# A change to a kernel

A Trainium2 kernel in Tile. Each change is traced through the code before it is run; then its result is given, and at the end why.

## The inputs

From the reference program:

~~~python
D_MODEL = 1024
BATCH = 1
SEQ = 2048
DEPTH = 1
CHUNK = 64
D_MIX = D_MODEL
LRU_WIDTH = D_MIX // 2
LRU_HEADS = 8
LRU_HEAD_DIM = LRU_WIDTH // LRU_HEADS
CONV_WIDTH = 4
LRU_C = 8.0
POOL_WIDTH = D_MIX - LRU_WIDTH
POOL_WINDOWS = (2, 4, 8, 16)
POOL_GROUPS = len(POOL_WINDOWS)
POOL_GROUP_DIM = POOL_WIDTH // POOL_GROUPS
D_IN = 2 * LRU_WIDTH + POOL_WIDTH
D_FF = ((8 * D_MODEL // 3 + 255) // 256) * 256
EPS = 1e-6
kernel_name = "hybrid_rglru_multiscale_pool_swiglu"
_first_inputs = setup_inputs
_narrow_inputs = setup_inputs
~~~

The reference program's inputs, by name, type and shape:

~~~text
x: float32 [1, 2048, 1024]
norm_mix_g: float32 [1, 1024]
w_in: float32 [1, 1024, 1536]
conv_w: float32 [1, 4, 512]
conv_b: float32 [1, 512]
gate_a_w: float32 [1, 8, 64, 64]
gate_a_b: float32 [1, 512]
gate_x_w: float32 [1, 8, 64, 64]
gate_x_b: float32 [1, 512]
lru_lambda: float32 [1, 512]
pool_w: float32 [1, 4, 128, 128]
pool_b: float32 [1, 512]
pool_scale: float32 [1, 512]
norm_lru_g: float32 [1, 512]
norm_pool_g: float32 [1, 512]
w_out: float32 [1, 1024, 1024]
norm_ffn_g: float32 [1, 1024]
ffn_w1: float32 [1, 1024, 2816]
ffn_w3: float32 [1, 1024, 2816]
ffn_w2: float32 [1, 2816, 1024]
final_norm_g: float32 [1024]
~~~

## The kernel

This version passes the check below.

~~~python
from contextlib import ExitStack
import numpy as np
import concourse.bass as bass
import concourse.tile as tile
from concourse import mybir
from concourse._compat import with_exitstack
F32 = mybir.dt.float32
F32R = mybir.dt.float32r
I32 = mybir.dt.int32
AF = mybir.ActivationFunctionType
ALU = mybir.AluOpType
PSUM = bass.MemoryType.PSUM
DRAM = bass.MemoryType.DRAM
P = 128
S = 2048
D = 1024
KC = D // P
W = 512
NB = W // P
NF = 22
T = 512
NCH = S // T
NH = 2
NP = NF // 2
WINDOWS = (2, 4, 8, 16)
EPS = 1e-6
N_BIG = {"x": 4, "r": 2, "m": 6, "o": 5}
N_T2 = {"up": 4, "tm": 2, "e": 2, "nr": 2, "r1": 1, "sx": 2, "sm": 3, "so": 3, "s": 4, "f": 5}
N_WSP, N_RAW = 4, 6
AHEAD = 400
FIRST = 1500
WARM = 9
GATES = 0
RSQRT_MAGIC = 1597463007.0
ON = {
    "w": "VP",
    "xc": "VPPV",
    "decay": "VAVA",
    "input": "PVPV",
    "gate": "PVVP",
    "norm": "VPVV",
    "sq_lru": "VPVV", "sq_pool": "PPVV", "sq_h1": "PVPPPVPP",
}
LAST = (
    (1, 0, T, "PPVPVPVV", (0, 1, 2, 3, 4, 6)),
    (0, 0, T // 2, "PPPPPPVV", (2, 5)),
    (0, T // 2, T, "PVVVVVVV", (2, 5)),
)
NOT_LAST = tuple((t, 0, T, "PPPPPPPP", (0, 2, 3, 5, 6)) for t in (1, 0))
SUM_AT = {("u", 1): (0, 7, 0), ("u", 2): (1, 8, 6), ("u", 3): (2, 9, 6), ("o", 1): (3, 7, 4)}
ORDER = "x1 m0 u1 x2 o0 x3 m1 u2 m2 u3 m3 o1 o2 H o3"
VEC = {}
_n = 0
for _name, _cols in (("g_mix", 8), ("conv_w", 16), ("conv_b", 4), ("ba", 4), ("bx", 4),
                     ("lam", 4), ("pool_b", 4), ("pool_s", 4), ("g_y", 8),
                     ("g_ffn", 8), ("g_out", 8)):
    VEC[_name] = (_n, _cols)
    _n += _cols
NV = _n
@with_exitstack
def trunk(ctx: ExitStack, tc: tile.TileContext, xT, w_io, w13, w2, gates, pool_w, w_inT, vecs,
          consts, outT):
    nc = tc.nc
    const = ctx.enter_context(tc.tile_pool(name="const", bufs=1))
    dram = ctx.enter_context(tc.tile_pool(name="dram", bufs=1, space=DRAM))
    vec = const.tile([P, NV], F32, name="vec")
    nc.sync.dma_start(vec, vecs)
    cst = const.tile([P, P + 16], F32, name="cst")
    ident = cst[:, 0:P]
    invc = cst[:, P:P + 16]
    ones = const.tile([P, 1], F32, name="ones")
    nc.vector.memset(ones, 1.0)
    warm = const.tile([P, 1], F32, name="warm")
    nc.scalar.activation(warm, ones, AF.Copy)
    def v(name, i=None):
        a, n = VEC[name]
        return vec[:, a:a + n] if i is None else vec[:, a + i:a + i + 1]
    hb = const.tile([P, 8], F32, name="hb")
    nc.vector.tensor_scalar(hb[:, 0:4], v("ba"), 0.5, None, ALU.mult)
    nc.vector.tensor_scalar(hb[:, 4:8], v("bx"), 0.5, None, ALU.mult)
    bs = const.tile([P, 4], F32, name="bs")
    nc.vector.tensor_tensor(bs, v("pool_b"), v("pool_s"), ALU.mult)
    def softplus_neg(lam):
        n = [0]
        def t(dt=F32):
            n[0] += 1
            return const.tile([P, 4], dt, name=f"sp{n[0]}", tag="sp", bufs=8)
        def ts(in0, s1, s2, o0, o1=None, dt=F32):
            o = t(dt)
            if o1 is None:
                nc.vector.tensor_scalar(o, in0, s1, None, o0)
            else:
                nc.vector.tensor_scalar(o, in0, s1, s2, o0, o1)
            return o
        def stt(in0, s, in1, o0, o1):
            o = t()
            nc.vector.scalar_tensor_tensor(o, in0, s, in1, o0, o1)
            return o
        neg = ts(lam, -1.0, None, ALU.mult)
        ab = t()
        nc.vector.tensor_tensor(ab, lam, neg, ALU.max)
        y = ts(ab, 80.0, -1.0, ALU.min, ALU.mult)
        magic = 12582912.0 + 127.0
        zn = ts(y, 1.4426950408889634, magic, ALU.mult, ALU.add)
        nf = ts(zn, magic, None, ALU.subtract)
        f = stt(nf, -0.693359375, y, ALU.mult, ALU.add)
        f = stt(nf, 2.12194440e-4, f, ALU.mult, ALU.add)
        coef = [1.0 / 5040, 1.0 / 720, 1.0 / 120, 1.0 / 24, 1.0 / 6, 0.5, 1.0, 1.0]
        p = ts(f, coef[0], coef[1], ALU.mult, ALU.add)
        for c in coef[2:]:
            q = t()
            nc.vector.tensor_tensor(q, p, f, ALU.mult)
            p = ts(q, c, None, ALU.add)
        pw = t(I32)
        nc.vector.tensor_scalar(pw, zn.bitcast(I32), 23, None, ALU.logical_shift_left)
        z = t()
        nc.vector.tensor_tensor(z, p, pw.bitcast(F32), ALU.mult)
        den = ts(z, 2.0, None, ALU.add)
        rec = t()
        nc.vector.reciprocal(rec, den)
        q = t()
        nc.vector.tensor_tensor(q, z, rec, ALU.mult)
        q2 = t()
        nc.vector.tensor_tensor(q2, q, q, ALU.mult)
        ks = [1.0 / k for k in (17, 15, 13, 11, 9, 7, 5, 3, 1)]
        p = ts(q2, ks[0], ks[1], ALU.mult, ALU.add)
        for c in ks[2:]:
            m = t()
            nc.vector.tensor_tensor(m, p, q2, ALU.mult)
            p = ts(m, c, None, ALU.add)
        l1p = stt(p, 2.0, q, ALU.mult, ALU.mult)
        return stt(neg, 0.0, l1p, ALU.max, ALU.add)
    h1_d = dram.tile([NCH, 2, P, NB, T], F32, name="h1_d")
    wp_d = dram.tile([NB, P, KC, P], F32, name="wp_d")
    h2_d = dram.tile([NCH, 2, P, NB, T], F32, name="h2_d")
    cio_d = dram.tile([20, 2, P, 2, W], F32, name="cio_d")
    c13_d = dram.tile([NP, 2, 7, P, 2, W], F32, name="c13_d")
    c2_d = dram.tile([NP, 7, P, 2, W], F32, name="c2_d")
    pool = ctx.enter_context(tc.tile_pool(name="pool", bufs=1))
    psum = ctx.enter_context(tc.tile_pool(name="psum", bufs=1, space=PSUM))
    def big(name, tag, dt=F32):
        return pool.tile([P, NB, T], dt, name=name, tag="big_" + tag, bufs=N_BIG[tag])
    def t2(name, tag, shape=(P, T), dt=F32):
        return pool.tile(list(shape), dt, name=name, tag="t2_" + tag, bufs=N_T2[tag])
    def wsp(name, shape):
        return pool.tile(list(shape), F32R, name=name, tag="wsp", bufs=N_WSP)
    n_kept = [0]
    def kept(cache):
        n_kept[0] += 1
        if n_kept[0] % 7 in (1, 3, 5):
            parts = []
            for i in range(2):
                t = pool.tile([P, W], F32, name="w_kept", tag="raw", bufs=N_RAW)
                nc.sync.dma_start(t, cache[:, i])
                parts.append(t.bitcast(F32R))
            return parts
        t = pool.tile([P, 2, W], F32, name="w_kept2", tag="wsp", bufs=N_WSP)
        nc.sync.dma_start(t, cache)
        t = t.bitcast(F32R)
        return t[:, 0], t[:, 1]
    def split_kept(src, cache, prepare=AHEAD, eng=None):
        w_ = wsp("w_hl", (P, 2, W))
        with tc.high_priority(prepare):
            split(w_[:, 0], w_[:, 1], src, eng)
        nc.sync.dma_start(cache, w_.bitcast(F32))
        return w_[:, 0], w_[:, 1]
    def load_raw(src, shape):
        raw = pool.tile(list(shape), F32, name="raw", tag="raw", bufs=N_RAW)
        nc.sync.dma_start(raw, src)
        return raw
    def bank(name):
        return psum.tile([P, T], F32, name=name, tag="mm", bufs=4)
    def bank_x(name, tag):
        return psum.tile([P, T], F32, name=name, tag="ps_" + tag, bufs=2)
    def small(name, n, dt=F32, **kw):
        return pool.tile([P, n], dt, name=name, **{"bufs": 2, **kw})
    def eng(what, i):
        return {"V": nc.vector, "P": nc.gpsimd}[ON[what][i % len(ON[what])]]
    def copy_a(out, in_):
        return nc.scalar.activation(out, in_, AF.Copy)
    def issue_after(later, earlier):
        tc.add_manual_dep(later.ins, earlier.ins.name, mybir.DependencyInfo(
            mybir.DependencyClass.NoSync, mybir.DependencyReason.DATA), reason="issue order")
    def split(hi, lo, src, eng=None):
        copy_a(hi, src)
        (eng or nc.vector).tensor_tensor(lo, src, hi.bitcast(F32), ALU.subtract)
    def mm3(ps, wh, wl, xh, xl, first, last, **kw):
        i = nc.tensor.matmul(ps, wh, xh, start=first, stop=False, **kw)
        nc.tensor.matmul(ps, wh, xl, start=False, stop=False, **kw)
        nc.tensor.matmul(ps, wl, xh, start=False, stop=last, **kw)
        return i
    last_nr = {}
    def norm_factor(ssq, width, tag="nr", ahead=0):
        with tc.high_priority(ahead):
            return spread(norm_root(ssq, width), tag)
    def norm_root(ssq, width):
        nt = ssq.shape[1] // P
        cols = bank_x("cols", "n")
        for t in range(nt):
            last_nr["sum"] = nc.tensor.matmul(cols[:, t:t + 1], ssq[:, t * P:(t + 1) * P], ones,
                                            start=(t == 0), stop=(t == nt - 1), skip_group_check=True)
            if t == 0:
                last_nr["first"] = last_nr["sum"]
        m = small("nr_m", nt, tag="nr_s", bufs=8)
        nc.vector.tensor_scalar(m, cols[:, 0:nt], 1.0 / width, EPS, ALU.mult, ALU.add)
        yi = small("nr_i", nt, I32, tag="nr_s", bufs=8)
        nc.vector.tensor_scalar(yi, m.bitcast(I32), -0.5, RSQRT_MAGIC, ALU.mult, ALU.add)
        y = yi.bitcast(F32)
        for k in range(3):
            a = small(f"nr_a{k}", nt, tag="nr_s", bufs=8)
            nc.vector.scalar_tensor_tensor(a, y, -0.5, y, ALU.mult, ALU.mult)
            b = small(f"nr_b{k}", nt, tag="nr_s", bufs=8)
            nc.vector.tensor_tensor(b, a, m, ALU.mult)
            y2 = small(f"nr_y{k}", nt, tag="nr_s", bufs=8)
            last_nr["root"] = nc.vector.scalar_tensor_tensor(y2, b, 1.5, y, ALU.add, ALU.mult)
            y = y2
        return y
    def spread(y, tag="nr"):
        nt = y.shape[1]
        bc = bank_x("bc", "n")
        for t in range(nt):
            last_nr["spread"] = nc.tensor.matmul(
                bc[:, t * P:(t + 1) * P], y[:, t:t + 1].broadcast_to([P, P]), ident,
                start=(t == 0), stop=(t == nt - 1), skip_group_check=True)
        r = t2("r", tag)[:, 0:nt * P]
        copy_a(r, bc[:, 0:nt * P])
        return r
    def add_sq(total, y, tag, eng):
        sq = t2("sq", tag)[:, 0:y.shape[1]]
        nc.scalar.activation(sq, y, AF.Square)
        if total is None:
            return sq
        eng.tensor_tensor(total, total, sq, ALU.add)
        return total
    gw = []
    def gate_weights():
        for i in range(2):
            raw = load_raw(gates[:, i * T:(i + 1) * T], (P, T))
            gw.append((t2("g_hi", "s", dt=F32R), t2("g_lo", "s", dt=F32R)))
            split(*gw[i], raw)
    def fold_pool(gi):
        maps = load_raw(pool_w, (P, NB, P))
        for h in range(2):
            wt = load_raw(w_inT[gi, :, NB * h:NB * (h + 1)], (P, NB, P))
            ps = bank_x("ps_w", "g")
            for k in range(NB):
                nc.tensor.matmul(ps[:, k * P:(k + 1) * P], wt[:, k], maps[:, gi],
                                 start=(k == 0), stop=(k == NB - 1), skip_group_check=True)
            w = t2("w_pool", "f", (P, NB, P))
            copy_a(w, ps.rearrange("p (k m) -> p k m", k=NB))
            nc.sync.dma_start(wp_d[gi, :, NB * h:NB * (h + 1)], w)
    state = {}
    lru_sum = {}
    def x_stage(c):
        parts, raws = [], []
        for h in range(2):
            x = big("x_raw", "r")
            if c == 0:
                for k in range(NB):
                    nc.scalar.dma_start(x[:, k], xT[c, h, :, k])
                if h == 0:
                    w0.extend(first_weights())
                    nc.sync.dma_start(cst, consts)
            else:
                nc.sync.dma_start(x, xT[c, h])
            raws.append(x)
        for h, x in enumerate(raws):
            xh, xl = big("x_hi", "x", F32R), big("x_lo", "x", F32R)
            for k in range(NB):
                g = v("g_mix", NB * h + k)
                with tc.high_priority(0 if c else AHEAD):
                    nc.scalar.activation(xh[:, k], x[:, k], AF.Copy, scale=g)
                    nc.vector.scalar_tensor_tensor(xl[:, k], x[:, k], g, xh[:, k].bitcast(F32),
                                                   ALU.mult, ALU.subtract)
            parts.append((xh, xl))
        total = None
        for h, x in enumerate(raws):
            for k in range(NB):
                with tc.high_priority(0 if c else FIRST):
                    total = add_sq(total, x[:, k], "sx" if c or total is None else ("sm", "so")[k % 2],
                                   nc.gpsimd if c else nc.vector)
        return norm_factor(total, D, "r1", 0 if c else FIRST), parts
    split_before = set()
    def weights(blk):
        if blk in split_before:
            return [kept(cio_d[blk, h]) for h in range(2)]
        split_before.add(blk)
        src = wp_d[blk - 8] if 8 <= blk < 12 else w_io[blk if blk < 8 else blk - 4]
        raw = [load_raw(src[:, NB * h:NB * (h + 1)], (P, NB, P)) for h in range(2)]
        return [split_kept(raw[h].rearrange("p k m -> p (k m)"), cio_d[blk, h], FIRST, eng("w", blk))
                for h in range(2)]
    unstored = []
    def first_weights():
        raw = {(h, b): load_raw(w_io[b, :, NB * h:NB * (h + 1)], (P, NB, P)) for h in range(2) for b in range(2)}
        ws = [[], []]
        for (h, b), r in raw.items():
            w_ = wsp("w_hl", (P, 2, W))
            with tc.high_priority(FIRST):
                split(w_[:, 0], w_[:, 1], r.rearrange("p k m -> p (k m)"))
            unstored.append((cio_d[b, h], w_))
            ws[b].append((w_[:, 0], w_[:, 1]))
        split_before.update((0, 1))
        return ws
    def project(blk0, nblk, parts, evacuate, at=None, first=False, stage=None):
        for i in range(nblk):
            if first and i == 3:
                gate_weights()
            if first and i == 7:
                for gi in range(NB):
                    fold_pool(gi)
            if first and i < 2:
                if i == 0:
                    side = [bank("ps"), bank("ps")]
                    for k in range(KC):
                        xh, xl = parts[k // NB]
                        col = slice(k % NB * P, k % NB * P + P)
                        for ps, ws in zip(side, w0):
                            wh, wl = ws[k // NB]
                            mm3(ps, wh[:, col], wl[:, col], xh[:, k % NB], xl[:, k % NB], k == 0, k == KC - 1)
                        if k % NB == NB - 1:
                            for _ in range(2):
                                cache, w_ = unstored.pop(0)
                                nc.sync.dma_start(cache, w_.bitcast(F32))
                with tc.high_priority(AHEAD):
                    evacuate(i, side[i])
                continue
            ws = weights(blk0 + i)
            ps = bank("ps")
            for k in range(KC):
                xh, xl = parts[k // NB]
                wh, wl = ws[k // NB]
                col = slice(k % NB * P, k % NB * P + P)
                i_ = mm3(ps, wh[:, col], wl[:, col], xh[:, k % NB], xl[:, k % NB], k == 0, k == KC - 1)
                if (i, k) == at:
                    issue_after(i_, last_nr["spread"])
                if SUM_AT.get(stage, (0,))[1:] == (i, k):
                    issue_after(lru_sum[SUM_AT[stage][0]], i_)
            with tc.high_priority(AHEAD):
                evacuate(i, ps)
    def u_stage(c, r1, parts):
        ul = big("u_l", "m")
        ug = big("u_g", "m")
        up = []
        def evacuate(blk, ps):
            if blk < 4:
                nc.vector.tensor_tensor(ul[:, blk], ps, r1, ALU.mult)
            elif blk < 8:
                nc.vector.tensor_tensor(ug[:, blk - 4], ps, r1, ALU.mult)
            else:
                gi = blk - 8
                u = t2(f"u_p{gi}", "up", (P, 16 + T))
                if c == 0:
                    nc.vector.memset(u[:, 0:16], 0.0)
                else:
                    nc.vector.tensor_copy(u[:, 0:16], state["halo_p", gi])
                nc.vector.tensor_tensor(u[:, 16:], ps, r1, ALU.mult)
                hl = small(f"hal_p{gi}", 16)
                nc.vector.tensor_copy(hl, u[:, T:T + 16])
                state["halo_p", gi] = hl
                up.append(u)
        project(0, 12, parts, evacuate, None if c else (3, 5), c == 0, ("u", c))
        return ul, ug, up
    def mixers(c, ul, ug, up):
        xc, t0, t1 = big("xc", "r" if c == NCH - 1 else "m"), big("t0", "m"), big("t1", "m")
        halo = state.get("halo_l")
        for b in range(NB):
            x, u = xc[:, b], ul[:, b]
            def tap(k):
                return v("conv_w", 4 * k + b)
            nc.vector.tensor_scalar(x, u, tap(3), v("conv_b", b), ALU.mult, ALU.add)
            for d in range(1, 4):
                nc.vector.scalar_tensor_tensor(x[:, d:], u[:, 0:T - d], tap(3 - d), x[:, d:],
                                               ALU.mult, ALU.add)
                if halo is not None:
                    nc.vector.scalar_tensor_tensor(x[:, 0:d], halo[:, 3 * b + 3 - d:3 * b + 3],
                                                   tap(3 - d), x[:, 0:d], ALU.mult, ALU.add)
            for gate, t in ((0, t0), (1, t1)):
                if gate == 0:
                    xh, xl = t2("xc_hi", "sm", dt=F32R), t2("xc_lo", "f", dt=F32R)
                    with tc.high_priority(AHEAD):
                        split(xh, xl, x, eng("xc", b))
                ps = bank_x("ps_g", "g")
                gh, gl = gw[gate]
                with tc.high_priority(GATES):
                    mm3(ps, gh[:, b * P:(b + 1) * P], gl[:, b * P:(b + 1) * P], xh, xl, True, True)
                nc.scalar.activation(t[:, b], ps, AF.Tanh, bias=hb[:, 4 * gate + b:4 * gate + b + 1], scale=0.5)
        hl = small("hal_l", 12)
        nc.vector.tensor_copy(hl.rearrange("p (b k) -> p b k", b=NB), ul[:, :, T - 3:])
        state["halo_l"] = hl
        for b in range(NB):
            d = t0[:, b]
            th = t2("th", "e")
            nc.scalar.activation(th, d, AF.Tanh, bias=sp2[:, b:b + 1], scale=sp2[:, b:b + 1])
            nc.scalar.activation(d, d, AF.Exp, bias=nsp4[:, b:b + 1], scale=nsp4[:, b:b + 1])
            nc.vector.scalar_tensor_tensor(d, d, 1.0, th, ALU.add, ALU.mult)
        for b in range(NB):
            d, ti, x = t0[:, b], t1[:, b], xc[:, b]
            m = t2("m", "e")
            nc.vector.scalar_tensor_tensor(m, d, 2.0, d, ALU.subtract, ALU.mult)
            nc.vector.tensor_scalar(m, m, -1.0, 1e-12, ALU.mult, ALU.max)
            nc.scalar.activation(m, m, AF.Sqrt, scale=0.25)
            if ON["decay"][b] == "A":
                nc.scalar.activation(d, d, AF.Copy, bias=1.0, scale=-1.0)
            else:
                nc.vector.tensor_scalar(d, d, -1.0, 1.0, ALU.mult, ALU.add)
            nc.vector.scalar_tensor_tensor(ti, ti, 1.0, x, ALU.add, ALU.mult)
            eng("input", b).tensor_tensor(ti, ti, m, ALU.mult)
            init = 0.0 if c == 0 else state["h", b]
            nc.vector.tensor_tensor_scan(x, d, ti, init, ALU.mult, ALU.add)
            hs = small(f"hs{b}", 1)
            nc.vector.tensor_copy(hs, x[:, T - 1:T])
            state["h", b] = hs
        for b in range(NB):
            nc.scalar.activation(ug[:, b], ug[:, b], AF.Gelu_apprx_tanh)
            eng("gate", b).tensor_tensor(ug[:, b], xc[:, b], ug[:, b], ALU.mult)
        yp = big("y_p", "r" if c == NCH - 1 else "m")
        for gi, w in enumerate(WINDOWS):
            u = up[gi]
            step, lo, cur = 1, 16 - (w - 1), u
            while step < w:
                nxt = t2("win", "tm", (P, 16 + T))
                a = lo + 2 * step - 1
                nc.gpsimd.tensor_tensor(nxt[:, a:], cur[:, a:], cur[:, a - step:16 + T - step], ALU.add)
                cur = nxt
                step *= 2
            pl = t2("pl", "sx")
            nc.vector.scalar_tensor_tensor(pl, cur[:, 16:], 1.0 / w, u[:, 16:], ALU.mult, ALU.subtract)
            if c == 0:
                first = small("first", 16)
                nc.vector.tensor_tensor(first[:, 0:w], cur[:, 16:16 + w], invc[:, 0:w], ALU.mult)
                nc.vector.tensor_tensor(pl[:, 0:w], first[:, 0:w], u[:, 16:16 + w], ALU.subtract)
            nc.scalar.activation(yp[:, gi], pl, AF.Identity, bias=bs[:, gi:gi + 1], scale=v("pool_s", gi))
        for y in (ug, yp):
            total = None
            for b in range(NB):
                total = add_sq(total, y[:, b], "sm", eng("sq_lru" if y is ug else "sq_pool", b))
            r = norm_factor(total, W, "nr", FIRST)
            if y is ug:
                lru_sum[c] = last_nr["first"]
            for b in range(NB):
                (eng("norm", b) if y is ug else nc.vector).tensor_tensor(y[:, b], y[:, b], r, ALU.mult)
        return ug, yp
    def y_split(ys):
        parts = []
        for grp, y in enumerate(ys):
            yh, yl = big("y_hi", "o", F32R), big("y_lo", "o", F32R)
            for b in range(NB):
                g = v("g_y", grp * NB + b)
                with tc.high_priority(FIRST):
                    nc.scalar.activation(yh[:, b], y[:, b], AF.Copy, scale=g)
                    nc.vector.scalar_tensor_tensor(yl[:, b], y[:, b], g, yh[:, b].bitcast(F32),
                                                   ALU.mult, ALU.subtract)
            parts.append((yh, yl))
        return parts
    def out_stage(c, parts):
        if c == NCH - 2:
            tiles = [big("h1", "x"), big("h1", "x")]
        else:
            tiles = [big("h1", "o")] + [t2("h1", "f").unsqueeze(1) for _ in range(NB)]
        hs, parts_of = [], []
        for x in tiles:
            n = x.shape[1]
            h, k = divmod(len(hs), NB)
            nc.sync.dma_start(x, xT[c, h, :, k:k + n])
            parts_of.append((x, h, k, n))
            hs += [x[:, i] for i in range(n)]
        total = [None]
        def evacuate(dc, ps):
            nc.vector.tensor_tensor(hs[dc], ps, hs[dc], ALU.add)
            total[0] = add_sq(total[0], hs[dc], "so", eng("sq_h1", dc))
        project(12, KC, parts, evacuate, stage=("o", c))
        for x, h, k, n in parts_of:
            nc.sync.dma_start(h1_d[c, h, :, k:k + n], x)
        r2 = norm_factor(total[0], D, "nr", AHEAD)
        def scale(after=None):
            for x, h, k, n in parts_of:
                for i in range(n):
                    j = nc.vector.scalar_tensor_tensor(x[:, i], x[:, i], v("g_ffn", NB * h + k + i), r2,
                                                       ALU.mult, ALU.mult)
                    if after:
                        issue_after(j, after)
                nc.sync.dma_start(h2_d[c, h, :, k:k + n], x)
        if c < NCH - 1:
            scale()
        else:
            later.append(scale)
    def a_part(hf, i, j, kk, tag="up"):
        t = t2("a", tag)
        nc.sync.dma_start(t, h2_d[2 * hf + i, j, :, kk])
        return t
    def h_load(hf, i, j, tag):
        hi, lo = big("h_hi", tag, F32R), big("h_lo", tag)
        nc.sync.dma_start(lo, h2_d[2 * hf + i, j])
        return hi, lo
    def split_at(q, kk, src):
        split(q[0][:, kk], q[1][:, kk].bitcast(F32R), src)
    def done(q):
        return q[0], q[1].bitcast(F32R)
    def h_direct(hf, i, j, tag):
        q = h_load(hf, i, j, tag)
        for kk in range(NB):
            split_at(q, kk, q[1][:, kk])
        return done(q)
    def h_s3(hf):
        q = h_load(hf, 0, 0, "m")
        for kk in range(NB):
            a = a_part(hf, 1, 0, kk)
            nc.vector.tensor_tensor(a, q[1][:, kk], a, ALU.subtract)
            split_at(q, kk, a)
        return done(q)
    def h_s124(hf):
        q1, q2, q4 = h_load(hf, 1, 0, "x"), h_load(hf, 0, 0, "o"), h_load(hf, 0, 1, "o")
        for kk in range(NB):
            a = a_part(hf, 1, 1, kk, "up" if hf else "sm")
            nc.vector.tensor_tensor(a, q1[1][:, kk], a, ALU.add)
            split_at(q1, kk, a)
            nc.vector.tensor_tensor(a, a, q2[1][:, kk], ALU.subtract)
            split_at(q2, kk, a)
            nc.vector.tensor_tensor(a, q4[1][:, kk], a, ALU.subtract)
            split_at(q4, kk, a)
        return done(q1), done(q2), done(q4)
    def ffn1(hf, j, w, ops, s, after):
        A11, S3, A12, A22 = ops[0]
        def quarter(r, c):
            return load_raw(w13[j, w, r, c], (P, NB, P)).rearrange("p k m -> p (k m)") if hf == 0 else None
        def comb(name, a, b, tag="up"):
            if hf:
                return None
            t = t2(name, tag)
            nc.gpsimd.tensor_tensor(t, a, b, ALU.subtract)
            return t
        def product(n, ps, a, b, fresh):
            wh, wl = split_kept(b, c13_d[j, w, n]) if hf == 0 else kept(c13_d[j, w, n])
            for kk in range(NB):
                col = slice(kk * P, kk * P + P)
                mm3(ps, wh[:, col], wl[:, col], a[0][:, kk], a[1][:, kk],
                    fresh and kk == 0, kk == NB - 1, skip_group_check=True)
        X, Y = bank("ps"), bank("ps")
        b11 = quarter(0, 0)
        product(0, X, A11, b11, True)
        u2 = t2("u2", "tm")
        with tc.high_priority(AHEAD):
            copy_a(u2, X)
        yield
        b22, b12 = quarter(1, 1), quarter(0, 1)
        product(1, Y, S3, comb("t3", b22, b12, "r1"), True)
        u3 = t2("u3", "tm")
        with tc.high_priority(AHEAD):
            copy_a(u3, Y)
        yield
        b21 = quarter(1, 0)
        product(2, X, A12, b21, False)
        after(X, 0)
        yield
        t1 = comb("t1", b12, b11)
        tt2 = comb("t2_", b22, t1)
        product(3, Y, A22, comb("t4", b21, tt2, "r1"), False)
        yield
        S1, S2, S4 = ops[1]
        Z, V = bank("ps"), bank("ps")
        product(4, Z, S2, tt2, True)
        nc.vector.tensor_tensor(u2, Z, u2, ALU.add)
        after((Y, u2), 2)
        nc.gpsimd.tensor_tensor(u3, u3, u2, ALU.add)
        yield
        product(5, V, S1, t1, True)
        with tc.high_priority(AHEAD):
            nc.vector.tensor_tensor(u3, V, u3, ALU.add)
        after((u3, None), 3)
        yield
        product(6, V, S4, b22, False)
        after((V, u2), 1)
        yield
    def ffn_gate(hf, j, ops):
        s = {}
        def quarter(q):
            s[q] = t2("s", "s")
            return s[q]
        def after(C, q):
            if q == 0:
                nc.scalar.activation(quarter(0), C, AF.Silu)
                return
            if q == 3:
                nc.scalar.activation(quarter(q), C[0], AF.Silu)
                return
            last["gate"] = nc.vector.tensor_tensor(quarter(q), C[0], C[1], ALU.add)
            nc.scalar.activation(s[q], s[q], AF.Silu)
        gates_out.append(s)
        yield from ffn1(hf, j, 0, ops, s, after)
    def ffn_up(hf, j, ops, s):
        def after(C, q):
            if q == 0:
                nc.vector.tensor_tensor(s[0], C, s[0], ALU.mult)
            else:
                t = t2("c", "nr") if q == 2 else C[1] if q == 1 else C[0]
                if q != 3:
                    nc.vector.tensor_tensor(t, C[0], C[1], ALU.add)
                (nc.gpsimd if q == 3 else nc.vector).tensor_tensor(s[q], s[q], t, ALU.mult)
        list(ffn1(hf, j, 1, ops, s, after))
    def operand(src, tag="f"):
        f = t2("f_hi", tag, dt=F32R), t2("f_lo", tag, dt=F32R)
        with tc.high_priority(AHEAD):
            split(*f, src)
        return f
    def ffn2(hf, j, s, acc, G):
        def quarter(r, c):
            return load_raw(w2[j, r, c], (P, W)) if hf == 0 else None
        a11, a12, a21, a22 = (s[q] for q in range(4))
        def comb(name, a, b, tag="up"):
            if hf:
                return None
            t = t2(name, tag)
            nc.gpsimd.tensor_tensor(t, a, b, ALU.subtract)
            return t
        def product(n, banks, a, b, fresh):
            wh, wl = split_kept(b, c2_d[j, n]) if hf == 0 else kept(c2_d[j, n])
            for dp, ps in enumerate(banks):
                col = slice(P * dp, P * (dp + 1))
                mm3(ps, wh[:, col], wl[:, col], a[0], a[1], fresh, True, skip_group_check=True)
        def add(banks, dst, by):
            for dp, ps in enumerate(banks):
                if by == "V":
                    nc.vector.tensor_tensor(dst[dp], ps, dst[dp], ALU.add)
                else:
                    e = t2("e", "e")
                    copy_a(e, ps)
                    nc.gpsimd.tensor_tensor(dst[dp], dst[dp], e, ALU.add)
        def banks(name):
            return [bank_x(name, "gn"[dp % 2]) for dp in range(NB)]
        def half(op, a, b, out=None):
            out = t2("sf", "nr") if out is None else out
            with tc.high_priority(AHEAD):
                nc.vector.tensor_tensor(out, a, b, op)
            return out
        g = [G[:, dp] for dp in range(NB)]
        c11, c12, c21, c22 = acc[0][0:NB], acc[0][NB:], acc[1][0:NB], acc[1][NB:]
        Y = banks("pY")
        b22, b12 = quarter(1, 1), quarter(0, 1)
        product(0, Y, operand(half(ALU.subtract, a11, a21)), comb("t3", b22, b12, "r1"), True)
        add(Y, c22, "P" if hf else "V")
        yield
        b11 = quarter(0, 0)
        t1 = comb("t1", b12, b11)
        tt2 = comb("t2_", b22, t1)
        b21 = quarter(1, 0)
        product(1, Y, operand(a22), comb("t4", b21, tt2, "r1"), False)
        add(Y, c21, "V")
        yield
        X = banks("pX")
        product(2, X, operand(a11), b11, True)
        if j:
            add(X, g, "P" if hf else "V")
        else:
            for dp in range(NB):
                copy_a(g[dp], X[dp])
        yield
        product(3, X, operand(a12), b21, False)
        add(X, c11, "V")
        yield
        s1 = half(ALU.add, a21, a22)
        s2 = half(ALU.subtract, s1, a11)
        Z = banks("pZ")
        product(4, Z, operand(s2), tt2, True)
        add(Z, g, "P")
        yield
        V = banks("pV")
        product(5, V, operand(s1), t1, True)
        add(V, c22, "V")
        yield
        product(6, V, operand(half(ALU.subtract, a12, s2, s2)), b22, False)
        add(V, c12, "V")
        yield
    def fold(acc, G):
        for dp in range(NB):
            for c in (acc[1][dp], acc[1][NB + dp], acc[0][NB + dp]):
                nc.gpsimd.tensor_tensor(c, c, G[:, dp], ALU.add)
    def ffn2_last(hf, s, acc):
        end = hf == NH - 1
        ws = []
        for h in range(2):
            for b in range(2):
                cache = c2_d[NP - 1, 2 * h + b]
                ws.append(split_kept(load_raw(w2[NP - 1, b, h], (P, W)), cache, 0) if hf == 0
                          else kept(cache))
        f = {q: operand(s[q], tag) for q, tag in ((2, "f"), (3, "f"), (0, "up" if end else "e"),
                                                  (1, "up" if end else "f"))}
        scales = []
        for t, a, z, *how in LAST if end else NOT_LAST:
            piece = [y[:, a:z] for y in acc[t]]
            for dc, y in enumerate(piece):
                ps = bank("p2")[:, 0:z - a]
                col = slice(P * (dc % NB), P * (dc % NB + 1))
                for b in range(2):
                    wh, wl = ws[2 * (dc // NB) + b]
                    fh, fl = f[2 * t + b]
                    i = mm3(ps, wh[:, col], wl[:, col], fh[:, a:z], fl[:, a:z], b == 0, b == 1)
                    if end and (t, a, dc, b) == (0, 0, 4, 0):
                        issue_after(i, last_nr["sum"])
                nc.vector.tensor_tensor(y, ps, y, ALU.add)
            scales.append(final_norm(hf, t, a, z, piece, *how))
            if (t, a, z) != (0, 0, T // 2):
                for scale in scales:
                    scale()
                scales.clear()
    halves = {}
    def load_acc(hf):
        first = []
        for h in range(2):
            halves[h] = big("acc", "r")
            nc.sync.dma_start(halves[h], h1_d[2 * hf, h])
            first += [halves[h][:, k] for k in range(NB)]
        second = []
        for dc in range(KC):
            a = t2("acc", ("sx", "sx", "sm", "sm", "sm", "so", "so", "so")[dc])
            nc.sync.dma_start(a, h1_d[2 * hf + 1, dc // NB, :, dc % NB])
            second.append(a)
        return first, second
    held = []
    def final_norm(hf, t, a, z, acc, sq_on, on_pool):
        end = hf == NH - 1
        total = None
        for k, y in enumerate(acc):
            with tc.high_priority(FIRST if end else 0):
                total = add_sq(total, y, "s" if end else "f", nc.vector if sq_on[k] == "V" else nc.gpsimd)
        for k in on_pool:
            nc.scalar.activation(acc[k], acc[k], AF.Copy, scale=v("g_out", k))
        with tc.high_priority(AHEAD if end else 0):
            root = norm_root(total, D)
        for i in held:
            issue_after(i, last_nr["root"])
        held.clear()
        def scale():
            with tc.high_priority(AHEAD if end else 0):
                r = spread(root)
            for k, y in enumerate(acc):
                if k in on_pool:
                    nc.gpsimd.tensor_tensor(y, y, r, ALU.mult)
                else:
                    i = nc.vector.scalar_tensor_tensor(y, y, v("g_out", k), r, ALU.mult, ALU.mult)
                    if end and t:
                        held.append(i)
                    elif end:
                        issue_after(i, last_nr["root"])
                h, k = divmod(k, NB)
                if z - a == T:
                    nc.sync.dma_start(outT[2 * hf + t, h, :, k], y)
                elif k % 2:
                    nc.sync.dma_start(outT[2 * hf + t, h, :, k - 1:k + 1, a:z], halves[h][:, k - 1:k + 1, a:z])
        return scale
    def h_first(hf):
        return h_direct(hf, 0, 0, "x"), h_s3(hf), h_direct(hf, 0, 1, "m"), h_direct(hf, 1, 1, "m")
    x, u, y = {}, {}, {}
    later, last = [], {}
    def run(*stages):
        for stage, c in stages:
            if stage == "x":
                x[c] = x_stage(c)
            elif stage == "u":
                u[c] = u_stage(c, *x.pop(c))
            elif stage == "m":
                y[c] = mixers(c, *u.pop(c))
            else:
                out_stage(c, y_split(y.pop(c)))
    w0 = []
    idle = t2("idle", "so")
    nc.gpsimd.memset(idle, 0.0)
    z = t2("idle_r", "so", dt=F32R)
    nc.gpsimd.tensor_copy(z, idle)
    ps = bank("ps_idle")
    for i in range(WARM):
        nc.tensor.matmul(ps, z[:, 0:P], z, start=True, stop=True)
    run(("x", 0), ("u", 0))
    sp = softplus_neg(v("lam"))
    sp2 = const.tile([P, 4], F32, name="sp2")
    nc.vector.tensor_scalar(sp2, sp, 2.0, None, ALU.mult)
    nsp4 = const.tile([P, 4], F32, name="nsp4")
    nc.vector.tensor_scalar(nsp4, sp, -4.0, None, ALU.mult)
    ops = None
    for w in ORDER.split():
        if w == "H":
            ops = [h_first(0), None]
        else:
            run((w[0], int(w[1])))
    gates_out = []
    gate = ffn_gate(0, 0, ops)
    for _ in range(2):
        next(gate)
    for hf in range(NH):
        ops[1] = h_s124(hf)
        list(gate)
        while later:
            later.pop()(last["gate"])
        acc = load_acc(hf)
        G = big("G", "o")
        for j in range(NP):
            s = gates_out.pop(0)
            if j == NP - 1:
                fold(acc, G)
            ffn_up(hf, j, ops, s)
            if j < NP - 1:
                streams = {"f": ffn2(hf, j, s, acc, G), "g": ffn_gate(hf, j + 1, ops)}
                for which in "fg" * 7:
                    next(streams[which])
        if hf + 1 < NH:
            ops = [h_first(hf + 1), None]
            gate = ffn_gate(hf + 1, 0, ops)
            for _ in range(4):
                next(gate)
        ffn2_last(hf, s, acc)
def kernel(**inputs):
    import concourse.bacc as _bacc
    from concourse.bass_utils import run_bass_kernel_spmd as _run
    def blocks(w, n, m):
        k = w.shape[0] // P
        return w.reshape(k, P, n, m).transpose(2, 1, 0, 3)
    def cols(a):
        return np.asarray(a).reshape(-1, P).T
    i = {k: np.asarray(a) for k, a in inputs.items()}
    f32 = np.float32
    arrays = {}
    arrays["xT"] = i["x"][0].reshape(NCH, T, 2, NB, P).transpose(0, 2, 4, 3, 1)
    w_io = np.concatenate([blocks(i["w_in"][0, :, :2 * W], 8, P), blocks(i["w_out"][0], 8, P)])
    arrays["w_io"] = w_io
    w13 = np.stack([blocks(i["ffn_w1"][0], NP, 2 * P), blocks(i["ffn_w3"][0], NP, 2 * P)], axis=1)
    arrays["w13"] = w13.reshape(NP, 2, P, 2, NB, 2, P).transpose(0, 1, 3, 5, 2, 4, 6)
    arrays["w2"] = i["ffn_w2"][0].reshape(NP, 2, P, 2, W).transpose(0, 1, 3, 2, 4)
    gates = np.zeros((P, 8, P), f32)
    for gi, name in enumerate(("gate_a_w", "gate_x_w")):
        for b in range(4):
            gates[0:64, 4 * gi + b, 0:64] = i[name][0, 2 * b]
            gates[64:128, 4 * gi + b, 64:128] = i[name][0, 2 * b + 1]
    arrays["gates"] = gates.reshape(P, 8 * P)
    arrays["pool_w"] = i["pool_w"][0].transpose(1, 0, 2)
    arrays["w_inT"] = i["w_in"][0, :, 2 * W:].reshape(KC, P, NB, P).transpose(2, 3, 0, 1)
    vec = {
        "g_mix": cols(i["norm_mix_g"]), "conv_w": cols(i["conv_w"]), "conv_b": cols(i["conv_b"]),
        "ba": cols(i["gate_a_b"]), "bx": cols(i["gate_x_b"]), "lam": cols(i["lru_lambda"]),
        "pool_b": cols(i["pool_b"]), "pool_s": cols(i["pool_scale"]),
        "g_y": np.concatenate([cols(i["norm_lru_g"]), cols(i["norm_pool_g"])], axis=1),
        "g_ffn": cols(i["norm_ffn_g"]), "g_out": cols(i["final_norm_g"]),
    }
    arrays["vecs"] = np.concatenate([vec[n] for n in VEC], axis=1)
    cst = np.zeros((P, P + 16), f32)
    cst[:, 0:P] = np.eye(P, dtype=f32)
    cst[:, P:] = (1.0 / np.arange(1, 17)).astype(f32)
    arrays["consts"] = cst
    nc = _bacc.Bacc("TRN2", target_bir_lowering=False, num_devices=1, dynamic_dma_scratch_size=64)
    arrays = {n: np.ascontiguousarray(a) for n, a in arrays.items()}
    args = [nc.dram_tensor(n, a.shape, mybir.dt.from_np(a.dtype), kind="ExternalInput").ap()
            for n, a in arrays.items()]
    out = nc.dram_tensor("outT", (NCH, 2, P, NB, T), F32, kind="ExternalOutput").ap()
    with tile.TileContext(nc, schedule_with_timeline_sim=True) as tc:
        trunk(tc, *args, out)
    r = _run(nc, [arrays], core_ids=[0])
    o = np.asarray(r.results[0]["outT"])
    return np.ascontiguousarray(o.transpose(0, 4, 1, 3, 2)).reshape(1, S, D)
~~~

## The check

Each version is built for the chip and then run in the instruction-level simulator with its race detector on. The run must end, and the outputs must be finite and agree with the reference within bounds. A version can fail by a data race, a semaphore race, a deadlock, NaN or inf, wrong values, a read of memory that it has not written, or a refusal by the build. The simulator fills memory that was never written with NaN and refuses most reads of bytes that still belong to an earlier tile. Tile gives a tile its slot at its first write; tiles of one tag take their slots in the order in which the code first writes them, while other ready work may be reordered; a deadlock over slots is found when the kernel is built. The race detector takes semaphore waits and drains, with what follows from them, as order. Queue order serves between TensorE's matmuls and transposes, except in the row-tile case below; on another engine it does not order a compute instruction's write after an earlier compute instruction's read, whatever the distance. It also counts as data races, when nothing orders them, two engines on one PSUM bank and 32-partition quadrant, reads included; two matmuls from different row tiles of one tiling mode into one bank and quadrant; and two Pool instructions in which different Q7 cores both read or both write the same 16 partitions, the cores being counted from each operand's start partition. A wait on an engine's compute instruction covers its earlier compute instructions. Most reads of SBUF or PSUM bytes last written under another tensor's name are refused, padding included.

## Change 1, to the kernel above

~~~diff
--- before.py
+++ after.py
@@ -201,19 +201,27 @@
                                             start=(t == 0), stop=(t == nt - 1), skip_group_check=True)
             if t == 0:
                 last_nr["first"] = last_nr["sum"]
-        m = small("nr_m", nt, tag="nr_s", bufs=8)
+        n = [2 * KC]
+        def there(dt=F32):
+            n[0] += KC
+            o = cols[:, n[0]:n[0] + nt]
+            return o.bitcast(I32) if dt is I32 else o
+        m = there()
         nc.vector.tensor_scalar(m, cols[:, 0:nt], 1.0 / width, EPS, ALU.mult, ALU.add)
-        yi = small("nr_i", nt, I32, tag="nr_s", bufs=8)
-        nc.vector.tensor_scalar(yi, m.bitcast(I32), -0.5, RSQRT_MAGIC, ALU.mult, ALU.add)
-        y = yi.bitcast(F32)
+        y = there(), small("nr_i", nt, tag="nr_s", bufs=8)
+        for o in y:
+            nc.vector.tensor_scalar(o.bitcast(I32), m.bitcast(I32), -0.5, RSQRT_MAGIC, ALU.mult, ALU.add)
         for k in range(3):
             a = small(f"nr_a{k}", nt, tag="nr_s", bufs=8)
-            nc.vector.scalar_tensor_tensor(a, y, -0.5, y, ALU.mult, ALU.mult)
+            nc.vector.scalar_tensor_tensor(a, y[0], -0.5, y[1], ALU.mult, ALU.mult)
             b = small(f"nr_b{k}", nt, tag="nr_s", bufs=8)
-            nc.vector.tensor_tensor(b, a, m, ALU.mult)
-            y2 = small(f"nr_y{k}", nt, tag="nr_s", bufs=8)
-            last_nr["root"] = nc.vector.scalar_tensor_tensor(y2, b, 1.5, y, ALU.add, ALU.mult)
+            nc.vector.tensor_tensor(b, m, a, ALU.mult)
+            y2 = [there()] if k < 2 else []
+            y2.append(small(f"nr_y{k}", nt, tag="nr_s", bufs=8))
+            for o in y2:
+                last_nr["root"] = nc.vector.scalar_tensor_tensor(o, b, 1.5, y[0], ALU.add, ALU.mult)
             y = y2
+        y = y[0]
         return y
     def spread(y, tag="nr"):
         nt = y.shape[1]
~~~

### Trace

**Step 1. Hunk.** There is one hunk, in `norm_root`. `m`, the seed and the iterates of k = 0 and 1 go into columns of `cols`, a [128, 512] F32 PSUM tile of tag `ps_n` (2 bufs, one bank each). SBUF twins of the seed and iterates stay in tag `nr_s` (8 bufs). The operands of `b` are swapped, and `y` becomes a pair and is then unwrapped.

**Step 2. Which columns does `there()` give?** `n = [2 * KC]` starts at 16, and each call adds 8 first.
- `m` is 24:24+nt.
- The seed is 32.
- The k=0 iterate is 40.
- The k=1 iterate is 48.
- For k=2, `[there()] if k < 2 else []` gives none.

nt is `ssq.shape[1] // P`: 4 for 512 columns, 2 for the half pieces of `LAST`. The widest range ends at 52, below 512 columns. The steps of 8 exceed nt, so no two ranges overlap, nor do they meet the sums in 0:nt. The bounds close.

**Step 3. Does any VectorE instruction take two PSUM tensors?** The Trainium skill's page on PSUM warns that a second PSUM input is read as zeros with no error, so every line is checked.
- `m`: one input, `cols[:, 0:nt]`; output PSUM.
- Seeds: one input, `m.bitcast(I32)`; outputs PSUM, then SBUF.
- `a`, k=0: `y[0]` is PSUM at 32, `y[1]` is the SBUF `nr_i`.
- `b`: `m` is PSUM, `a` is SBUF.
- New iterate: `b` is SBUF, `y[0]` is PSUM at 32; outputs PSUM 40, then SBUF `nr_y0`.
- k=1: `a` takes PSUM 40 and SBUF `nr_y0`; the iterate writes PSUM 48 and `nr_y1`.
- k=2: `a` takes PSUM 48 and SBUF `nr_y1`; the iterate takes `b` and PSUM 48 and writes only SBUF `nr_y2`.

No instruction has two PSUM inputs. The twin exists because of this rule, and it is present in each round.

**Step 4. Are the dtypes legal in PSUM?** The writes are F32 and I32, both 4 bytes, at offsets 96, 128, 160 and 192 bytes, all aligned. The narrow-write fault cannot arise. The engine is VectorE, which may read and write PSUM. `there(dt)` is only called with the default; integer views come from `.bitcast(I32)` on a slice of the same tile, so no other tensor's name appears. All operands start at partition 0.

**Step 5. Are values unchanged?** The seed is computed twice by the same expression from the same `m`, so both copies agree. `a = -0.5*y*y`; `b = m*a`, the same product as before; the new iterate is `(b + 1.5) * y`. After k=2, `y` is a one-element list and `y = y[0]` is the SBUF tile. `spread` takes it as stationary operand through `y[:, t:t + 1].broadcast_to([P, P])`, and `y.shape[1]` is nt. TensorE therefore reads SBUF, never PSUM.

**Step 6. Is anything read before its write?** `m` is written before the seeds; both seeds before `a`; both iterates before the next round. Each read covers exactly nt columns just written under `cols`. The unwritten columns, such as 4:24 when nt is 4, are never read.

**Step 7. Could TensorE and VectorE meet in the bank?** The nt sum matmuls all write `cols[:, 0:nt]`, and the first VectorE line reads that whole range, so it waits for the last of them. Every later access to this bank under this tile is by VectorE. Its own read-after-write pairs are tracked through the tile accesses and get waits where needed. The next tile in the bank is first written only after the release, which depends on all accessors, including the k=2 read of column 48. ScalarE does not touch `cols`; `copy_a` reads `bc`, another tile.

**Step 8. Do VectorE writes disturb accumulation?** They neither set nor clear `has_written`. Later `bc` and `cols` matmuls open with `start=(t == 0)`, which clears the whole bank for the four quadrants written, and the others overwrite. The `pY`, `pX`, `pZ` and `pV` banks of tag `ps_n` open with `fresh` true; `product(1, Y, ...)`, `product(3, X, ...)` and `product(6, V, ...)` continue in the same tile. Stale numbers at 24:52 cannot be added in.

**Step 9. Does the longer life of `cols` close a cycle over slots?** `cols` used to be free after `m`; now it lives until the k=2 iterate. In the mixers the order in `ps_n` is cols, bc, cols, bc. `bc` takes the other slot while its root finishes, and the next `cols` waits only for a root. That root needs VectorE and `nr_s` slots, neither of which waits on a later `ps_n` tile.

The tight place is `LAST`: cols1, bc1, cols2, cols3, bc2, bc3, since the scale of `(0, 0, T // 2)` is delayed. cols2 follows root1; cols3 follows the copy out of bc1; bc2 takes the slot of cols2 once root2 ends. Root2 waits on neither bc2 nor root3.

**Step 10. `nr_s`.** Eleven tiles per root become ten: `nr_i` plus nine. Suppose a2, the eighth tile of root3, lands on the slot of the second root's result. It then waits for spread2, which needs only bc2; by step 9 bc2 needs root2 and not root3. The chain moves. Within a root, `y[1]` is live with `a`, then `a` with `b`, about two at once, below 8.

**Step 11. Manual edges.** `last_nr["root"]` is the last write of the inner loop; at k=2 that is the one SBUF write, the same role as before. `held` scales of piece 1 follow root2, and root2 does not need their `r`. `first`, `sum` and `spread` are untouched.

**Step 12. Weighing.** The riskiest new access is `scalar_tensor_tensor(a, y[0], -0.5, y[1], ...)`, with its PSUM and SBUF pair. It is closed by `y2.append(small(...))` in every round and by the `nr_i` twin for the first. The next risk is the longer hold of `ps_n`, closed by root2 depending on nothing later. No fault was found; the forecast is that the version should pass with the same values, the remaining doubt being a builder check on these PSUM forms.

Verdict before the run: it passes the check (chance of passing: 91 in 100).

### Result

The version passed the check.

## Why change 1 passed

A near version was refused by the build:

~~~text
AssertionError: scalar_tensor_tensor: in0 and in1 cannot both be in PSUM; an instruction reads at most one non-scalar input from PSUM (copy one to SBUF first)
  line 761, in run: x[c] = x_stage(c)
  line 286, in x_stage: return norm_factor(total, D, "r1", 0 if c else FIRST), parts
  line 195, in norm_factor: return spread(norm_root(ssq, width), tag)
  line 215, in norm_root: nc.vector.scalar_tensor_tensor(a, y, -0.5, y, ALU.mult, ALU.mult)
~~~

From that version to this one:

~~~diff
--- before.py
+++ after.py
@@ -209,14 +209,18 @@
         m = there()
         nc.vector.tensor_scalar(m, cols[:, 0:nt], 1.0 / width, EPS, ALU.mult, ALU.add)
-        y = there()
-        nc.vector.tensor_scalar(y.bitcast(I32), m.bitcast(I32), -0.5, RSQRT_MAGIC, ALU.mult, ALU.add)
+        y = there(), small("nr_i", nt, tag="nr_s", bufs=8)
+        for o in y:
+            nc.vector.tensor_scalar(o.bitcast(I32), m.bitcast(I32), -0.5, RSQRT_MAGIC, ALU.mult, ALU.add)
         for k in range(3):
             a = small(f"nr_a{k}", nt, tag="nr_s", bufs=8)
-            nc.vector.scalar_tensor_tensor(a, y, -0.5, y, ALU.mult, ALU.mult)
+            nc.vector.scalar_tensor_tensor(a, y[0], -0.5, y[1], ALU.mult, ALU.mult)
             b = small(f"nr_b{k}", nt, tag="nr_s", bufs=8)
             nc.vector.tensor_tensor(b, m, a, ALU.mult)
-            y2 = there() if k < 2 else small("nr_y", nt, tag="nr_s", bufs=8)
-            last_nr["root"] = nc.vector.scalar_tensor_tensor(y2, b, 1.5, y, ALU.add, ALU.mult)
+            y2 = [there()] if k < 2 else []
+            y2.append(small(f"nr_y{k}", nt, tag="nr_s", bufs=8))
+            for o in y2:
+                last_nr["root"] = nc.vector.scalar_tensor_tensor(o, b, 1.5, y[0], ALU.add, ALU.mult)
             y = y2
+        y = y[0]
         return y
     def spread(y, tag="nr"):
~~~

The change moves `m`, the seed and the first two iterates into `cols`, one PSUM bank. It could most easily break at the squaring, which uses the iterate twice. The Trainium skill's PSUM page states the rule: a VectorE instruction may take at most one tensor input from PSUM, and a second is read as zeros without an error. The builder's message states the same limit.

The near version kept one PSUM copy and wrote `scalar_tensor_tensor(a, y, -0.5, y, ...)`. The build refused that line: "in0 and in1 cannot both be in PSUM". Here `y = there(), small("nr_i", ...)` and `y2.append(small(...))` keep an SBUF twin in every round. Squaring reads `y[0]` from PSUM and `y[1]` from SBUF. The other two-tensor lines pair PSUM `m` or `y[0]` with SBUF `a` or `b`. At k = 2 no PSUM copy is made, so `y[0]` is the SBUF `nr_y2` that TensorE reads in `spread`.

Holding `cols` longer closes no slot cycle: root2 can finish before `bc2` takes a slot, and spread2 then frees the result that root3 may wait on. The writes are 4-byte and lie in columns 24 to 51, clear of the sums in 0 to 3.

The trace in hindsight. Step 3 decided it, by placing each operand of all three rounds in PSUM or SBUF. Step 9 has one false detail: "`bc` takes the other slot while its root finishes". The first write of `bc` is the `spread` matmul, which reads the root's final `y`, so `bc` gets its slot only after that root ends. The absence of a cycle still follows. The other counts hold on recount: columns end at 52, byte offsets are 96, 128, 160 and 192, and ten `nr_s` tiles replace eleven, with a2 the eighth. The result settles the doubt about a builder check on the PSUM forms and the slot-cycle doubts of steps 9 and 10. Values on a chip are not run.

To carry over. When VectorE intermediates move from SBUF into PSUM, check every instruction with two tensor inputs, in each round, for both lying in PSUM, above all where one value is used twice as in a square.
